# A change to a kernel

A Trainium2 kernel in Tile. Each change is traced through the code before it is run; then its result is given, and at the end why.

## The inputs

From the reference program:

~~~python
D_MODEL = 1024
BATCH = 1
SEQ = 256
DEPTH = 2
GRID_W = 64
CTX_LEN = 256
HEAD_DIM = 64
N_MIXERS = 4
GROUP_W = D_MODEL // N_MIXERS
HEADS = GROUP_W // HEAD_DIM
KV_HEADS_A = HEADS // 2
KV_HEADS_D = HEADS // 2
DIFF_DIM = HEAD_DIM // 2
WINDOW = 128
BLOCK_Q = 128
NA_ROWS = 8
NA_COLS = 16
ROPE_BASE = 10000.0
N_EXPERTS = 16
N_EXPERT_GROUPS = 4
EXPERTS_PER_GROUP = N_EXPERTS // N_EXPERT_GROUPS
TOP_K = 2
D_EXPERT = D_MODEL // 2
MOE_BLOCK = 256
ADA_CHUNKS = 6
EPS = 1e-6
NEG = -1e30
F32 = jnp.float32
COL_SIZES = (HEADS * HEAD_DIM, KV_HEADS_A * HEAD_DIM, KV_HEADS_A * HEAD_DIM,
             HEADS * HEAD_DIM, HEADS * HEAD_DIM, HEADS * HEAD_DIM,
             HEADS * 2 * DIFF_DIM, HEADS * 2 * DIFF_DIM, HEADS * HEAD_DIM,
             HEADS * HEAD_DIM, KV_HEADS_D * HEAD_DIM, KV_HEADS_D * HEAD_DIM)
D_IN = sum(COL_SIZES)
kernel_name = "hybrid_headgroup_diffusion_moe_trunk"
_drawn_inputs = setup_inputs
def setup_inputs(seed: int = 0) -> dict:
    key = jax.random.key(seed)
    ks = jax.random.split(key, 23)
    D = D_MODEL
    def nrm(k, shape, s):
        return jax.random.normal(k, shape, jnp.float32) * s
    def gain(k, shape):
        return 1.0 + 0.02 * jax.random.normal(k, shape, jnp.float32)
    return {
        "x": nrm(ks[0], (BATCH, SEQ, D), 1.0),
        "c": nrm(ks[1], (BATCH, D), 1.0),
        "ctx": nrm(ks[2], (BATCH, CTX_LEN, D), 1.0),
        "c_ctx": nrm(ks[3], (D,), 1.0),
        "ada_w": nrm(ks[4], (DEPTH, D, ADA_CHUNKS * D), 0.25 * D ** -0.5),
        "ada_b": nrm(ks[5], (DEPTH, ADA_CHUNKS * D), 0.02),
        "norm_mix_g": gain(ks[6], (DEPTH, D)),
        "norm_ffn_g": gain(ks[7], (DEPTH, D)),
        "w_in": nrm(ks[8], (DEPTH, D, D_IN), D ** -0.5),
        "qk_g_win": gain(ks[9], (DEPTH, 2, HEAD_DIM)),
        "qk_g_na": gain(ks[10], (DEPTH, 2, HEAD_DIM)),
        "qk_g_diff": gain(ks[11], (DEPTH, 2, DIFF_DIM)),
        "qk_g_gqa": gain(ks[12], (DEPTH, 2, HEAD_DIM)),
        "sink_win": nrm(ks[13], (DEPTH, HEADS), 0.5),
        "rpb_na": nrm(ks[14], (DEPTH, HEADS, 2 * NA_ROWS - 1, 2 * NA_COLS - 1), 0.1),
        "lambda_diff": nrm(ks[15], (DEPTH, 4, DIFF_DIM), 0.1),
        "out_gain": gain(ks[16], (DEPTH, D)),
        "w_out": nrm(ks[17], (DEPTH, D, D), D ** -0.5),
        "router_w": nrm(ks[18], (D, N_EXPERTS), D ** -0.5),
        "router_b": nrm(ks[19], (N_EXPERTS,), 0.01),
        "w_gate": nrm(ks[20], (DEPTH, N_EXPERTS, D, D_EXPERT), D ** -0.5),
        "w_up": nrm(ks[21], (DEPTH, N_EXPERTS, D, D_EXPERT), D ** -0.5),
        "w_down": nrm(ks[22], (DEPTH, N_EXPERTS, D_EXPERT, D), D_EXPERT ** -0.5),
    }
def setup_inputs(seed=0):
    import zlib
    import numpy as np
    out = dict(_drawn_inputs(seed))
    spreads = {}
    factors = {'norm_mix_g': 5.553,
     'norm_ffn_g': 3.436,
     'qk_g_win': 8.0,
     'qk_g_na': 8.0,
     'qk_g_diff': 8.0,
     'qk_g_gqa': 8.0,
     'sink_win': 8.0,
     'rpb_na': 6.792,
     'lambda_diff': 4.655,
     'out_gain': 8.0}
    for name, (base, spread) in spreads.items():
        noise = np.random.default_rng([zlib.crc32(name.encode()), seed]).standard_normal(out[name].shape)
        drawn = base * np.exp(spread * noise) if base else spread * noise
        out[name] = __import__('jax').numpy.asarray(drawn.astype(out[name].dtype))
    for name, factor in factors.items():
        out[name] = (out[name] * factor).astype(out[name].dtype)
    return out
~~~

## The kernel

This version passes the check below. Parts that the changes do not touch are left out, as marked.

~~~python
import math
from contextlib import ExitStack, nullcontext
import numpy as np
import concourse.bass as bass
import concourse.tile as tile
from concourse import mybir
from concourse.ap import dram_disjoint_views
from concourse.masks import make_identity
F32 = mybir.dt.float32
F32R = mybir.dt.float32r
F16 = mybir.dt.float16
BF16 = mybir.dt.bfloat16
I32 = mybir.dt.int32
AF = mybir.ActivationFunctionType
OP = mybir.AluOpType
AX = mybir.AxisListType
D = 1024
L = 2
# ... lines 19 to 21 left out
NE = 16
# ... lines 23 to 33 left out
RWN = 1176
# ... lines 35 to 41 left out
def body(tc, a, dbg=None):
    nc = tc.nc
    ctx = ExitStack()
    V, S, G, PE = nc.vector, nc.scalar, nc.gpsimd, nc.tensor
    def pool(name, bufs=1, space=None, stack=None, side=None):
        kw = {} if space is None else dict(space=space)
        if side is not None:
# ... lines 49 to 70 left out
    state = dict(emit=0, dma=None)
# ... lines 72 to 88 left out
    def stream(out, in_):
        with tc.issue_after(state["dma"]) if state["dma"] is not None else nullcontext():
            state["dma"] = nc.sync.dma_start(out, in_).ins
    def pump():
        while slots_free and state["emit"] < len(jobs):
            nm, view, src = jobs[state["emit"]]
# ... lines 95 to 100 left out
            tv = t.rearrange("p (k n) -> p k n", n=view)
            stream(tv, src.rearrange("(k p) n -> p k n", p=128))
            issued.append((nm, x, tv))
            state["emit"] += 1
# ... lines 105 to 128 left out
    for l in range(L):
# ... lines 130 to 135 left out
        for i, nm in enumerate(order):
# ... lines 137 to 143 left out
        for e in range(NE + 1):
            for hk in range(2):
                for nm in ("w_gate", "w_up"):
                    if e < NE:
# ... lines 148 to 166 left out
    V.tensor_scalar(e1, e1, 1.0, None, op0=OP.add)
# ... lines 168 to 170 left out
    def load_X(p, src, ts, dma):
        xx = p.tile([128, len(ts), D], F32, name=f"x{ts[0]}")
        for i, t in enumerate(ts):
# ... lines 174 to 178 left out
    identr = const.tile([128, 128], F32R, name="identr")
    V.tensor_copy(identr, ident)
    sel4 = const.tile([128, 16], F32, name="sel4")
    V.tensor_copy(sel4, ident[:, 0:16])
    for c in range(1, 4):
        V.tensor_add(sel4, sel4, ident[:, 32 * c:32 * c + 16])
    iot = const.tile([128, 128], F32, name="iot")
    G.iota(iot, pattern=[[1, 128]], base=0, channel_multiplier=0, allow_small_or_imprecise_dtypes=True)
    iot1 = const.tile([128, 128], F32, name="iot1")
    G.iota(iot1, pattern=[[1, 128]], base=1, channel_multiplier=0, allow_small_or_imprecise_dtypes=True)
    pcol = const.tile([128, 1], F32, name="pcol")
    G.iota(pcol, pattern=[[1, 1]], base=0, channel_multiplier=1, allow_small_or_imprecise_dtypes=True)
    mhalf = const.tile([128, 32], F32, name="mhalf")
    V.memset(mhalf, -0.5)
    def late_consts():
        C = {}
        C["upper"] = const.tile([128, 128], BF16, name="upper")
        V.tensor_scalar(C["upper"], iot, pcol, None, op0=OP.is_gt)
        C["ones_b"] = const.tile([128, 128], BF16, name="ones_b")
        V.memset(C["ones_b"], 1.0)
        C["ind2"] = const.tile([128, 2], F32, name="ind2")
        V.memset(C["ind2"], 0.0)
        for c in range(2):
            V.memset(C["ind2"][64 * c:64 * c + 64, c:c + 1], 1.0)
        C["sel"] = const.tile([128, 4, 128], F32, name="selm")
        C["selm"] = C["sel"][0:8]
        for i in range(4):
            for c in range(2):
                V.tensor_copy(C["selm"][:, i, 64 * c:64 * c + 64],
                              ident[0:8, 2 * i + c:2 * i + c + 1].to_broadcast([8, 64]))
        C["tri"] = tri.rearrange("p (t n) -> p t n", n=128)
        V.tensor_scalar(C["tri"][:, 0], iot, pcol, -NEG, op0=OP.is_gt, op1=OP.mult)
        V.tensor_scalar(C["tri"][:, 1], iot, pcol, -NEG, op0=OP.is_lt, op1=OP.mult)
        half = C["half"] = const.tile([128, 2], F32, name="half")
        V.tensor_scalar(half[:, 0:1], pcol, 64.0, None, op0=OP.is_ge)
        V.tensor_scalar(half[:, 1:2], pcol, 32.0, half[:, 0:1], op0=OP.is_ge, op1=OP.add)
        V.tensor_scalar(half[:, 1:2], pcol, 96.0, half[:, 1:2], op0=OP.is_ge, op1=OP.add)
        for nm, n, b in (("rep64", 64, 0), ("rep32", 32, 64)):
            C[nm] = const.tile([128, 128], F16, name=nm)
            V.memset(C[nm], 0.0)
            for c in range(128 // n):
                V.tensor_copy(C[nm][b:b + n, n * c:n * c + n], ident[b:b + n, b:b + n])
        C["offs"] = const.tile([128, 2], F32, name="offs")
        V.memset(C["offs"][:, 0:1], 1024.0)
        V.memset(C["offs"][:, 1:2], 2048.0)
# ... lines 224 to 230 stand in the diff
        C["tie"] = const.tile([128, 4, 4], F32, name="tie")
        V.memset(C["tie"], 0.0)
        for i in range(1, 4):
            V.memset(C["tie"][:, i, 0:i], -1.2e-38)
        C["rwp"] = rwp
        V.memset(C["rwp"], 0.0)
        V.tensor_copy(C["rwp"][:, :, 0:16], pkv("rw").rearrange("p (k e) -> p k e", e=16))
        return C
    def rsqrt(out, x, d, c=1.0):
        V.tensor_scalar(x, x, 1.0 / (d * c * c), EPS / (c * c), op0=OP.mult, op1=OP.add)
        state["pow"] = G.tensor_tensor(out, x, mhalf[:x.shape[0], :x.shape[1]], op=OP.pow).ins
    modT = [const.tile([128, 2, 32], F32, name=f"modT{l}") for l in range(L)]
    amd = dram.tile([32, 512], F32, name="amd")
    acur = {}
    def ada_step(scr):
        l, cg, k = ada_run.pop(0)
        if k == 0:
            acur["p"] = psum("ada")
            ab = acur["b"] = scr.tile([128, 512], F32, name="abr")
            G.memset(ab, 0.0)
            for s in range(2):
                nc.scalar.dma_start(ab[s:128:32], a["ada_b"][l, 2048 * cg:2048 * cg + 2048].rearrange("(c n) -> c n", c=4))
        pa, ab = acur["p"], acur["b"]
        w = next_w(f"ada{l}{cg}")
        for c in range(4):
            PE.matmul(pa[32 * c:32 * c + 32], lhsT=sc[:, k], rhs=w[:, 0, 512 * c:512 * c + 512],
                      start=k == 0, stop=k == 7)
        done_w()
        if k < 7:
            return
        V.tensor_add(ab, pa, ab)
        if cg:
            for s in range(2):
                r0 = ((l * 2 + cg - 1) * 2 + s) * 4
                nc.scalar.dma_start(amd[r0:r0 + 4], ab[s:128:32])
        pt = psum("tr").rearrange("p (q n) -> p q n", n=128)
        for q in range(4):
            PE.transpose(pt[:, q], ab[:, 128 * q:128 * q + 128], ident)
        c0, c1, d0 = ((0, 4, 0), (2, 4, 16), (0, 2, 24))[cg]
        for s in range(2):
            V.tensor_copy(modT[l][:, s, d0:d0 + 4 * (c1 - c0)].rearrange("p (c q) -> p c q", q=4),
                          pt[:, :, 32 * c0 + s:32 * c1:32].rearrange("p q c -> p c q"))
    def ada_block(j, scr):
        pa = psum(("ada", "o")[j % 2])
        with tc.high_priority(200):
# ... lines 276 to 316 left out
    def lambdas(l):
# ... lines 318 to 324 left out
        V.tensor_scalar(lamt[:, 3:4], lamt[:, 2:3], lam_init, -1.0, op0=OP.add, op1=OP.mult)
# ... lines 326 to 332 left out
    def make_hT(l, hTh, hTl, scr, ready):
        gs = small.tile([128, 2, 8], F32, name="gs", bufs=1)
        for s in range(2):
            xns = []
            for t in (2 * s, 2 * s + 1):
# ... lines 338 to 340 left out
                V.tensor_scalar(xn, X[t], r, None, op0=OP.mult)
                xns.append(xn)
            V.scalar_tensor_tensor(gs[:, s], modT[l][:, s, 8:16], 1.0, pkv("nmg")[:, 8 * l:8 * l + 8],
                                   op0=OP.add, op1=OP.mult)
# ... lines 345 to 379 left out
    def products(acc, hT, wp, t, ks, first=True, last=True):
        hh, hl = hT
        c = slice(128 * t, 128 * t + 128)
        for k in ks:
            for i, (lh, rh) in enumerate(((hh, 0), (hl, 0), (hh, 1))):
                PE.matmul(acc, lhsT=lh[:, k, c], rhs=wp[k // 2][:, rh, k % 2], start=first and k == 0 and i == 0,
                          stop=last and k == 7 and i == 2)
    def begin(hT, scr, ws):
# ... lines 388 to 390 left out
        def norm(t):
            r = stat(t, scr)
            xn = scr.tile([128, D], F32, name="xn", bufs=4)
            V.tensor_scalar(xn, X[t], r, None, op0=OP.mult)
# ... lines 395 to 399 left out
        for kp in range(4):
# ... lines 401 to 405 left out
            V.scalar_tensor_tensor(gs[:, :, o], modT[0][:, :, 8 + 2 * kp:10 + 2 * kp], 1.0,
                                   pkv("nmg")[:, o].unsqueeze(1).to_broadcast([128, 2, 2]), op0=OP.add, op1=OP.mult)
# ... lines 408 to 423 left out
        stream(rw, bass.AP(tensor=a["rows"].tensor, offset=a["rows"].offset, ap=[[0, 128], [1, RWN]]))
        stream(cn, a["cn"])
        return {nm: accs}
    class Mixer:
# ... lines 428 to 432 left out
        def project(self, nm, tiles, done):
            l = self.l
            begun = self.begun.pop(nm, None)
            if begun is None:
# ... lines 437 to 439 left out
            for i, t in enumerate(tiles):
                if begun is None:
# ... lines 442 to 447 left out
                if later is not None:
# ... lines 449 to 454 left out
        def heads(self, nm, g, nh, d, rope, isq, v=None):
# ... lines 456 to 463 left out
            def done(t, acc):
# ... lines 465 to 470 left out
                if v is not None:
# ... lines 472 to 474 left out
                with prefer(self.l, -150, -100):
# ... lines 476 to 488 left out
                    V.scalar_tensor_tensor(u3, u3, -1.0 if isq else 1.0, r.unsqueeze(2).to_broadcast([128, nh, d]),
                                           op0=OP.mult, op1=OP.mult)
# ... lines 491 to 533 left out
        def scores(self, key, unit_q, units_k, t, k0):
            s = psum("S")
            n = len(units_k)
            for i, uk in enumerate(units_k):
# ... lines 538 to 546 left out
        def soft(self, s, t, k0, key, h, z, scale=-1.0):
# ... lines 548 to 552 left out
            if key == "B" and lat:
# ... lines 554 to 556 left out
                V.scalar_tensor_tensor(b3, b3, -1.0, cn[:, 384:448].unsqueeze(1).to_broadcast([128, 4, 64]),
                                       op0=OP.mult, op1=OP.add)
# ... lines 559 to 561 left out
            if key == "A":
                sk = rwv("sink")[:, 4 * self.l + h:4 * self.l + h + 1]
                V.tensor_scalar(nm[:, 1:2], sk, -1.0, nm_, op0=OP.mult, op1=OP.min)
                nm_ = nm[:, 1:2]
            if scale != -1.0:
                V.tensor_scalar(nm[:, 1:2], nm_, -scale, None, op0=OP.mult)
# ... lines 568 to 574 left out
        def attend(self, key, st):
# ... lines 576 to 584 left out
            for j in range(2):
                PTs = [self.sm.tile([128, 4, 256], F32, name="PT", bufs=self.nPT) for _ in range(2)]
                for tt in range(2):
                    for c in range(2):
# ... lines 589 to 595 left out
                        else:
# ... lines 597 to 601 left out
                            V.scalar_tensor_tensor(lr[:, 1:2], lr[:, 1:2], z, lamt[:, 3:4], op0=OP.mult, op1=OP.mult)
                            V.scalar_tensor_tensor(p[:, k0:512], p2[:, k0:512], lr[:, 1:2], p[:, k0:512],
                                                   op0=OP.mult, op1=OP.add)
# ... lines 605 to 646 left out
            for j in range(2):
                V.scalar_tensor_tensor(y[:, j], oT[:, 256 * j:256 * j + 256],
                                       pkv("og")[:, 8 * l + c0 + j:8 * l + c0 + j + 1],
                                       rb[:, 256 * j:256 * j + 256], op0=OP.mult, op1=OP.mult)
        def out_pass(self, keys, w, ts, gate, scr, eng):
            for t in ts:
                for h in range(2):
                    acc = psum("mm")
                    kk = [(key, i) for key in keys for i in range(2)]
                    for n, (key, i) in enumerate(kk):
                        PE.matmul(acc, lhsT=self.yT[key][:, t // 2, i, 128 * (t % 2):128 * (t % 2) + 128],
                                  rhs=w[key][:, i, 512 * h:512 * h + 512], start=n == 0, stop=n == len(kk) - 1)
                    z = scr.tile([128, 512], F32, name="z", bufs=2)
                    V.tensor_mul(z, acc, gate[t // 2][:, 512 * h:512 * h + 512])
                    x = X[t][:, 512 * h:512 * h + 512]
                    eng.tensor_add(x, x, z)
                yield t
    h2d = [dram.tile([512 - 256 * l, D], F32, name=f"h2d{l}") for l in range(L)]
    yd = [dram.tile([1024 - 512 * l, D], F32, name=f"yd{l}") for l in range(L)]
    x1d = dram.tile([256, D], F32, name="x1d")
    class Moe:
        def __init__(self, l, tiles, pers, scr):
            self.l, self.tiles, self.scr = l, tiles, scr
            nt = self.nt = len(tiles)
            CAP = self.CAP = CAPS[l]
            self.posm = pers.tile([128, nt, NE], F32, name="posm")
            self.mx = pers.tile([128, 2], F32, name="mx")
            self.mxi = pers.tile([1, 1], I32, name="mxi")
            self.persistent(pers)
            self.score = scr.tile([128, nt, 16], F32, name="score")
            ns = nt // 2
            self.gs = pers.tile([128, ns, 8], F32, name="gs")
            self.rwm, self.cb = [], scr.tile([128, ns, 16], F32, name="cb")
            for s in range(ns):
                V.scalar_tensor_tensor(self.gs[:, s], modT[l][:, s, 24:32], 1.0, pkv("nfg")[:, 8 * l:8 * l + 8],
                                       op0=OP.add, op1=OP.mult)
                rwm = scr.tile([128, 8, 32], F32, name=f"rwm{s}")
                V.tensor_mul(rwm, C["rwp"], self.gs[:, s].unsqueeze(2).to_broadcast([128, 8, 32]))
                self.rwm.append(rwm)
                pc = psum("S")
                for k in range(8):
                    PE.matmul(pc[:16, 0:1], lhsT=C["rwp"][:, k, 0:16], rhs=modT[l][:, s, 16 + k:17 + k],
                              start=k == 0, stop=k == 7)
                cc = scr.tile([16, 128], F32, name="cc")
                V.tensor_copy(cc, pc[:16, 0:1].to_broadcast([16, 128]))
                pb = psum("S")
                PE.matmul(pb[:, 0:16], lhsT=cc, rhs=ident[0:16, 0:16], start=True, stop=True)
                V.tensor_copy(self.cb[:, s], pb[:, 0:16])
        def persistent(self, pers):
            nt, CAP = self.nt, self.CAP
            self.wts = pers.tile([128, nt, 2], F32, name="wts")
            self.idx_g = pers.tile([CAP, NE], I32, name="idxg")
            self.idx64 = pers.tile([128, NE], I32, name="idx64")
# ... lines 700 to 707 stand in the diff
            nc.scalar.dma_start(nfg, bass.AP(tensor=a["norm_ffn_g"].tensor, offset=a["norm_ffn_g"].offset + l * D,
                                             ap=[[0, 128], [1, D]]))
            for s in range(2):
                gb = self.gb[s] = scr.tile([128, D], F32, name=f"gb{s}")
                sb = self.sb[s] = scr.tile([128, D], F32, name=f"sb{s}")
                bcast(sb, l, s, 3)
                bcast(gb, l, s, 4)
                V.scalar_tensor_tensor(gb, gb, 1.0, nfg, op0=OP.add, op1=OP.mult)
        def keep(self, i, t, r):
            h2 = self.scr.tile([128, D], F32, name="h2", bufs=3)
            nc.scalar.activation(h2, X[t], AF.Copy, scale=r)
            G.tensor_tensor(h2, h2, self.gb[t // 2], op=OP.mult)
            G.tensor_tensor(h2, h2, self.sb[t // 2], op=OP.add)
            nc.sync.dma_start(h2d[self.l][128 * i:128 * i + 128], h2)
        def token_tile(self, t):
            l, scr, i = self.l, self.scr, self.tiles.index(t)
            s = t // 2
            r = stat(t, scr)
            xT = scr.tile([128, 8, 128], F32, name="h2T", bufs=1)
            for hk in range(2):
                pt = psum("tr").rearrange("p (q n) -> p q n", n=128)
                for k in range(4):
                    PE.transpose(pt[:, k], X[t][:, 512 * hk + 128 * k:512 * hk + 128 * k + 128], ident)
                evac(xT[:, 4 * hk:4 * hk + 4], pt, every=2)
            pl = psum("S")[:, 0:128]
            for j in range(2):
                for c in range(4):
                    PE.matmul(pl[32 * c:32 * c + 32], lhsT=self.rwm[s][:, 2 * c + j], rhs=xT[:, 2 * c + j],
                              start=j == 0, stop=j == 1)
            lg = scr.tile([128, 128], F32, name="lg", bufs=2)
            S.activation(lg, pl, AF.Copy)
            plt = psum("S")[:, 0:16]
            PE.matmul(plt, lhsT=lg, rhs=sel4, start=True, stop=True)
            V.scalar_tensor_tensor(self.score[:, i], plt, r, self.cb[:, s], op0=OP.mult, op1=OP.add)
            S.activation(self.score[:, i], self.score[:, i], AF.Exp, scale=-1.0)
            self.keep(i, t, r)
        def route(self):
            l, scr, nt, CAP = self.l, self.scr, self.nt, self.CAP
            n16 = 16 * nt
            posm, score = self.posm, self.score
            sf = score.rearrange("p t e -> p (t e)")
            V.tensor_scalar(sf, sf, 1.0, None, op0=OP.add)
            V.reciprocal(sf, sf)
            sel = scr.tile([128, nt, 16], F32, name="sel")
            V.tensor_add(sel, score, rwv("rb").unsqueeze(1).to_broadcast([128, nt, 16]))
            def rank(src, g, nm):
                d = scr.tile([128, 512], F32, name="z", bufs=2)[:, :nt * g * 16].rearrange("p (n i j) -> p n i j", i=4, j=4)
                V.tensor_sub(d, src.unsqueeze(2).to_broadcast([128, nt * g, 4, 4]),
                             src.unsqueeze(3).to_broadcast([128, nt * g, 4, 4]))
                V.tensor_tensor(d, d, C["tie"].unsqueeze(1).to_broadcast([128, nt * g, 4, 4]), op=OP.is_gt)
                rk = scr.tile([128, nt * g, 4], F32, name="r" + nm)
                V.tensor_reduce(rk, d, axis=AX.X, op=OP.add)
                return rk
            sel4 = sel.rearrange("p t (g x) -> p (t g) x", x=4)
            rk = rank(sel4, 4, "e")
            V.scalar_tensor_tensor(sel4, rk, 2.0, sel4, op0=OP.is_lt, op1=OP.mult)
            gsc = scr.tile([128, nt * 4], F32, name="gsc")
            V.tensor_reduce(gsc, sel4, axis=AX.X, op=OP.add)
            gr = rank(gsc.rearrange("p (t g) -> p t g", g=4), 1, "g").rearrange("p t g -> p (t g)")
            V.tensor_scalar(gr, gr, 0.0, None, op0=OP.is_equal)
            grb = gr.unsqueeze(2).to_broadcast([128, nt * 4, 4])
            Mb = scr.tile([128, nt, 16], BF16, name="Mb")
            M = scr.tile([128, nt, 16], F32, name="M")
            oh = scr.tile([128, 2, nt, 16], F32, name="oh")
            for o in (Mb, M):
                V.scalar_tensor_tensor(o.rearrange("p t (g x) -> p (t g) x", x=4), rk, 2.0, grb, op0=OP.is_lt, op1=OP.mult)
            if CAP > 64:
                m4, o4 = (o.rearrange("p t (g x) -> p (t g) x", x=4) for o in (M, oh[:, 1]))
                V.memset(o4[:, :, 0], 0.0)
                V.tensor_mul(o4[:, :, 1], m4[:, :, 0], m4[:, :, 1])
                V.tensor_tensor(o4[:, :, 2], m4[:, :, 2], m4[:, :, 3], op=OP.is_gt)
                V.tensor_copy(o4[:, :, 3], m4[:, :, 3])
                V.tensor_sub(oh[:, 0], M, oh[:, 1])
            pp = psum("S")
            for i in range(nt + 1):
                for j in range(min(i + 1, nt)):
                    PE.matmul(pp[:, 16 * i:16 * i + 16], lhsT=C["upper"] if i == j else C["ones_b"], rhs=Mb[:, j],
                              start=j == 0, stop=j == min(i, nt - 1))
            V.scalar_tensor_tensor(posm, pp[:, :n16].rearrange("p (t e) -> p t e", e=16), 1.0, M, op0=OP.add, op1=OP.mult)
            self.tables(oh, M, pp)
        def tables(self, oh, M, pp):
            nt, scr, score, idv = self.nt, self.scr, self.score, self.idv
# ... lines 790 to 796 stand in the diff
            def rest():
                V.tensor_mul(wv, oh, score.unsqueeze(1).to_broadcast([128, 2, nt, 16]))
                V.tensor_reduce(w2, wv, axis=AX.X, op=OP.add)
                V.tensor_add(wsum, w2[:, 0], w2[:, 1])
                V.reciprocal(wsum, wsum)
                V.tensor_mul(self.wts.rearrange("p t k -> p k t"), w2, wsum.unsqueeze(1).to_broadcast([128, 2, nt]))
                V.tensor_reduce(self.mx[:, 0:1], pp[:, n16:n16 + 16], axis=AX.X, op=OP.max)
                V.tensor_copy(self.mxi, self.mx[0:1, 0:1])
            self.rest = rest
        def slot_batch(self, e0, n):
            nt, CAP, scr = self.nt, self.CAP, self.p2
            c4 = slice(e0, e0 + n)
            pi = psum("o")
            for ee in range(n):
                self.slots(CAP, lambda i: self.posm[:, i, e0 + ee:e0 + ee + 1], lambda i: self.idv[:, i, e0 + ee],
                           pi[:CAP, 2 * ee:2 * ee + 2], scr)
            V.tensor_scalar(self.idx_g[:, c4], pi[:CAP, 0:2 * n:2], 1024.0, None, op0=OP.add)
            dd = scr.tile([128, 8], F16, name="dd", bufs=2)
            V.tensor_scalar(dd[:CAP, :n], pi[:CAP, 1:2 * n:2], 2048.0, None, op0=OP.add)
            pr = psum("S")
            PE.matmul(pr[:, 0:n], lhsT=C["rep64"][:CAP], rhs=dd[:CAP, :n], start=True, stop=True)
            V.tensor_scalar(self.idx64[:, c4], pr[:, 0:n], 2.0, C["half"][:, 0:1], op0=OP.mult, op1=OP.add)
            if CAP > 64:
# ... lines 820 to 826 stand in the diff
            self.gsl = []
            for i in range(2):
                gt = t4k.tile([128, D], F32, name="t4k", bufs=4)
                G.memset(gt, 0.0)
                self.gsl.append(gt)
                self.gather(gt[:self.CAP], self.idx_g[:, i:i + 1])
        def slots(self, n, pos_ap, idv_ap, p_i, scr):
            nt = self.nt
            for i in range(nt):
                o_ = scr.tile([128, 128], F16, name="ohs", bufs=4)
                V.tensor_scalar(o_[:, :n], iot1[:, :n], pos_ap(i), None, op0=OP.is_equal)
                PE.matmul(p_i, lhsT=o_[:, :n], rhs=idv_ap(i), start=i == 0, stop=i == nt - 1)
        def gather(self, gt, ix):
            G.indirect_dma_start(out=gt, out_offset=None, in_=h2d[self.l][:, :],
# ... lines 841 to 850 stand in the diff
                pt = psum("tr").rearrange("p (q n) -> p q n", n=128)
                for k in range(4):
                    PE.transpose(pt[:, k, :n], gt[:n, 512 * hk + 128 * k:512 * hk + 128 * k + 128], ident[:n, :n])
                evac(xT[:, 4 * hk:4 * hk + 4], pt[:, :, :n], every=2)
            return xT
        def tokens(self, e):
            xT = self.to_xT(self.gsl[e % 2], self.CAP)
            if e == 0:
                self.slot_batch(2, 2)
            if e + 2 < NE:
                self.gather(self.gsl[e % 2][:self.CAP], self.idx_g[:, e + 2:e + 3])
            return xT
        def first(self, e, between=None):
            l, CAP = self.l, self.CAP
            xT = self.xt.pop(e)
            pa = psum("mm")
            pb = psum(("ada", "o")[e % 2]) if CAP > 64 else None
            for hk in range(2):
                w = [next_w(f"e{l}"), next_w(f"e{l}")]
                for k in range(4):
                    for c in range(2):
                        PE.matmul(pa[64 * c:64 * c + 64], lhsT=xT[:, 4 * hk + k, 0:64], rhs=w[c][:, k],
                                  start=hk == 0 and k == 0, stop=hk == 1 and k == 3)
                if CAP > 64:
                    for k in range(4):
                        for c in range(4):
                            PE.matmul(pb[32 * c:32 * c + 32, 0:256], lhsT=xT[:, 4 * hk + k, 64:96],
                                      rhs=w[c // 2][:, k, 256 * (c % 2):256 * (c % 2) + 256],
                                      start=hk == 0 and k == 0, stop=hk == 1 and k == 3)
                done_w(2)
                if hk == 0 and between is not None:
                    between()
            return pa, pb
        def tk(self):
            t = t4k.tile([128, D], F32, name="t4k", bufs=4)
            self.sg2 = t[64:128, 0:256]
            return t[0:64, 0:512], t[0:64, 512:1024]
        def wide(self):
            t = t4k.tile([128, D], F32, name="t4k", bufs=4)
            return t[:, 0:512], t[:, 512:1024]
        def hidden(self, pa, pb):
            p2 = self.p2
            sg, h = self.tk()
            S.activation(sg, pa[0:64], AF.Silu)
            V.tensor_mul(h, sg, pa[64:128])
            pt = psum("tr").rearrange("p (q n) -> p q n", n=64)
            n = 4
            for k in range(4):
                PE.transpose(pt[:, k], h[:, 128 * k:128 * k + 128], ident[0:64, 0:64])
            if pb is not None:
                h2 = p2.tile([64, 256], F32, name="hh2", bufs=2)
                S.activation(self.sg2, pb[0:64, 0:256], AF.Silu)
                V.tensor_mul(h2, self.sg2, pb[64:128, 0:256])
                for k in range(2):
                    PE.transpose(pt[:, 4 + k], h2[:, 128 * k:128 * k + 128], ident[0:64, 0:64])
                n = 6
            hT = p2.tile([128, 8 if self.CAP > 64 else 4, 64], F32, name="hT", bufs=2 if self.CAP > 64 else 1)
            S.activation(hT[:, :n], pt[:, :n], AF.Copy)
            self.hT = hT
        def second(self, e):
            l, hT = self.l, self.hT
            py = psum("S")
            py2 = psum("S") if self.CAP > 64 else None
            for hf in range(2):
                wd = next_w(f"e{l}")
                for g in range(2):
                    f = 2 * hf + g
                    for c in range(2):
                        PE.matmul(py[64 * c:64 * c + 64], lhsT=hT[:, f], rhs=wd[:, g, 512 * c:512 * c + 512],
                                  start=f == 0, stop=f == 3)
                if py2 is not None:
                    for g in range(2):
                        f = 2 * hf + g
                        for c in range(4):
                            PE.matmul(py2[32 * c:32 * c + 32, 0:256],
                                      lhsT=hT[:, 4 + f % 2, 32 * (f // 2):32 * (f // 2) + 32],
                                      rhs=wd[:, g, 256 * c:256 * c + 256], start=f == 0, stop=f == 3)
                done_w()
            self.store(e, py, py2)
        def gates(self, e):
            g = self.p2.tile([128, 768], F32, name="gsel", bufs=2)
            for i, h in ((0, slice(0, 512)), (1, slice(512, 768)))[:2 if self.CAP > 64 else 1]:
                S.activation(g[:, h], self.g5[1][:, h], AF.Copy, scale=self.isl[:, i, 1, e:e + 1])
                V.scalar_tensor_tensor(g[:, h], self.g5[0][:, h], self.isl[:, i, 0, e:e + 1], g[:, h],
                                       op0=OP.mult, op1=OP.add)
            return g
        def store(self, e, py, py2):
            p2 = self.p2
            g = self.gates(e)
            y = p2.tile([128, 512], F32, name="y", bufs=2)
            V.tensor_mul(y, py, g[:, 0:512])
# ... lines 942 to 949 stand in the diff
            self.fetch(0)
            p = self.first(0, lambda: self.fetch(1))
            for e in range(NE):
                if e % 4 == 0 and e + 4 < NE:
                    self.slot_batch(e + 4, 4)
                q = self.next(e, p)
                self.second(e)
# ... lines 957 to 963 stand in the diff
                self.xt[e] = self.tokens(e)
        def next(self, e, p):
            def between():
                self.hidden(*p)
                self.fetch(e + 2)
            if e + 1 < NE:
                return self.first(e + 1, between)
            self.hidden(*p)
        def overflow(self):
            l, nt, CAP, p2 = self.l, self.nt, self.CAP, self.p2
            state["dma"] = None
            v = nc.values_load(self.mxi[:1, :1], min_val=0, max_val=512)
            with tc.If(v > CAP):
                ecol = p2.tile([128, 1], F32, name="ecol")
                V.memset(ecol, 0.0)
                with tc.For_i(0, NE, 1) as ei:
                    eq = p2.tile([128, 16], F32, name="eq")
                    V.tensor_scalar(eq, iot[:, 0:16], ecol, None, op0=OP.is_equal)
                    V.tensor_scalar(ecol, ecol, 1.0, None, op0=OP.add)
                    pe_ = p2.tile([128, nt, 16], F32, name="pe_")
                    eqb = eq.unsqueeze(1).to_broadcast([128, nt, 16])
                    V.tensor_mul(pe_, self.posm, eqb)
                    pos = p2.tile([128, nt], F32, name="pos")
                    V.tensor_reduce(pos, pe_, axis=AX.X, op=OP.add)
                    idc = p2.tile([128, nt, 2], F16, name="idc")
                    for k in range(2):
                        V.tensor_mul(pe_, self.idv[:, :, :, k], eqb)
                        idf = p2.tile([128, nt], F32, name="idf")
                        V.tensor_reduce(idf, pe_, axis=AX.X, op=OP.add)
                        V.tensor_copy(idc[:, :, k], idf)
                    for b in range(-(-(128 * nt - CAP) // 128)):
                        posb = p2.tile([128, nt], F32, name="posb")
                        V.tensor_scalar(posb, pos, -float(CAP + 128 * b), None, op0=OP.add)
                        pi = psum("o")
                        self.slots(128, lambda i: posb[:, i:i + 1], lambda i: idc[:, i], pi[:, 0:2], p2)
                        ix = p2.tile([128, 2], I32, name="ix")
                        V.tensor_add(ix, pi[:, 0:2], C["offs"])
                        self.gather(self.gsl[0], ix[:, 0:1])
                        y = self.general(ei, self.to_xT(self.gsl[0], 128))
# ... lines 1003 to 1009 stand in the diff
                                r = mod_row(l, s, 5) + c
                                nc.sync.dma_start(g, amd[r:r + 1].to_broadcast([128, 512]))
                                if s:
                                    V.scalar_tensor_tensor(z, g, ms, z, op0=OP.mult, op1=OP.add)
                                else:
                                    V.tensor_scalar(z, g, ms, None, op0=OP.mult)
                            V.tensor_mul(y[:, h], y[:, h], z)
                        self.scatter(ix[:, 1:2], y, 1)
        def general(self, ei, xT):
            l, p2 = self.l, self.p2
            pgs = []
            for nm in ("w_gate", "w_up"):
                pg = psum("mm")
                for k in range(8):
                    wk = p2.tile([128, 1, 512], F32, name="wk", bufs=2)
                    nc.sync.dma_start(wk, a[nm][l, bass.ds(ei, 1), 128 * k:128 * k + 128].rearrange("e p n -> p e n"))
                    PE.matmul(pg, lhsT=xT[:, k], rhs=wk[:, 0], start=k == 0, stop=k == 7)
                pgs.append(pg)
            sg, h = self.wide()
            S.activation(sg, pgs[0], AF.Silu)
            V.tensor_mul(h, sg, pgs[1])
            pt = psum("tr").rearrange("p (q n) -> p q n", n=128)
            for k in range(4):
                PE.transpose(pt[:, k], h[:, 128 * k:128 * k + 128], ident)
            hT = p2.tile([128, 4, 128], F32, name="hT", bufs=2)
            S.activation(hT, pt, AF.Copy)
            y = p2.tile([128, D], F32, name="yo")
            for hf in range(2):
                py = psum("S")
                for f in range(4):
                    wk = p2.tile([128, 1, 512], F32, name="wk", bufs=2)
                    nc.sync.dma_start(wk, a["w_down"][l, bass.ds(ei, 1), 128 * f:128 * f + 128,
                                                      512 * hf:512 * hf + 512].rearrange("e p n -> p e n"))
# ... lines 1043 to 1051 stand in the diff
                yy[0] = self.early[t]
# ... lines 1053 to 1060 stand in the diff
    class MoeOnChip(Moe):
        def persistent(self, pers):
            self.tw = pers.tile([128, self.nt, NE, 2], F32, name="tw")
            self.ms = pers.tile([128, self.nt, NE], F32, name="ms")
            self.cnt = pers.tile([128, NE], F32, name="cnt")
            self.wsum = pers.tile([128, self.nt], F32, name="wsum")
            self.h2s = {}
        def keep(self, i, t, r):
            hi, lo = self.h2s[i] = [t4k.tile([128, D], F32R, name="t4k", bufs=4) for _ in range(2)]
            S.activation(hi, X[t], AF.Copy, scale=r)
            if i == 0:
                V.scalar_tensor_tensor(lo, X[t], r, hi.bitcast(F32), op0=OP.mult, op1=OP.subtract)
                return
            for c in range(2):
                h = slice(512 * c, 512 * c + 512)
                z = self.scr.tile([128, 512], F32, name="zn", bufs=2)
                G.tensor_scalar(z, X[t][:, h], r, None, op0=OP.mult)
                G.tensor_sub(lo[:, h], z, hi[:, h].bitcast(F32))
        def modulated(self, xT, px, d):
            sc, sh = self.gs[:, 0, d:d + 1], modT[self.l][:, 0, 16 + d:17 + d]
            if d % 2:
                V.tensor_scalar(xT, px, sc, sh, op0=OP.mult, op1=OP.add)
            else:
                S.activation(xT, px, AF.Identity, bias=sh, scale=sc)
        def tables(self, oh, M, pp):
            nt, scr, tw = self.nt, self.scr, self.tw
            n16 = 16 * nt
            ms, wsum = self.ms, self.wsum
            for t in range(nt):
                G.tensor_scalar(tw[:, t, :, 0], iot[:, 0:16], 0.0, C["tok"][:, t:t + 1], op0=OP.mult, op1=OP.add)
            V.tensor_mul(ms, M, self.score)
            V.tensor_copy(self.cnt, pp[:, n16:n16 + 16])
            def rest():
                V.tensor_reduce(wsum, ms, axis=AX.X, op=OP.add)
                V.reciprocal(wsum, wsum)
                V.tensor_mul(tw[:, :, :, 1], ms, wsum.unsqueeze(2).to_broadcast([128, nt, 16]))
                V.tensor_reduce(self.mx[:, 0:1], self.cnt, axis=AX.X, op=OP.max)
                V.tensor_copy(self.mxi, self.mx[0:1, 0:1])
            self.rest = rest
        def batch(self, e0):
            p2, nt, n = self.p2, self.nt, 4
            OH = []
            for t in range(nt):
                o = p2.tile([128, n, 2, 64], F32R, name=f"OH{t}")
                V.tensor_tensor(o, iot1[:, 0:64].unsqueeze(1).unsqueeze(1).to_broadcast([128, n, 2, 64]),
                                self.posm[:, t, e0:e0 + n].unsqueeze(2).unsqueeze(3).to_broadcast([128, n, 2, 64]),
# ... lines 1107 to 1121 left out
            self.OH, self.last = OH, mm.ins
# ... lines 1123 to 1141 left out
        def store(self, e, py, py2):
# ... lines 1143 to 1149 left out
            V.scalar_tensor_tensor(y, py, sw[:, 1:2], self.gate, op0=OP.mult, op1=OP.mult)
# ... lines 1151 to 1154 left out
            def add():
                for t in range(nt):
                    for c in range(2):
                        PE.matmul(self.acc[t, c], lhsT=oT[:, t], rhs=ys[:, c], start=False, stop=e == NE - 1)
            self.todo.append(add)
        def experts(self, p2):
# ... lines 1161 to 1167 left out
            with tc.issue_after(self.last):
# ... lines 1169 to 1173 left out
            for e in range(NE):
                q = self.next(e, p)
                if e % 4 == 2 and e + 2 < NE:
# ... lines 1177 to 1180 left out
                if e % 4 == 2 and e + 2 < NE:
# ... lines 1182 to 1199 left out
        def overflow(self):
            nt, CAP, p2 = self.nt, self.CAP, self.p2
            state["dma"] = None
            v = nc.values_load(self.mxi[:1, :1], min_val=0, max_val=512)
            with tc.If(v > CAP):
                ecol = p2.tile([128, 1], F32, name="ecol")
                V.memset(ecol, 0.0)
                with tc.For_i(0, NE, 1) as ei:
# ... lines 1208 to 1213 left out
                    for k, src in enumerate((self.posm, self.tw[:, :, :, 1])):
                        V.tensor_mul(pe_, src, eqb)
                        V.tensor_reduce(pos[:, :, k], pe_, axis=AX.X, op=OP.add)
                    for b in range(-(-(128 * nt - CAP) // 128)):
# ... lines 1218 to 1232 left out
                        for t in range(nt):
                            V.tensor_scalar(OH[t], OH[t], pos[:, t, 1:2], None, op0=OP.mult)
# ... lines 1235 to 1251 left out
    C = {}
    for l in range(L):
# ... lines 1254 to 1286 left out
        for g, g1 in zip(GROUPS, GROUPS[1:]):
            m.chunks(g)
            with tc.issue_after(state["pow"]):
# ... lines 1290 to 1295 left out
        dma = stream if NC[l] else nc.scalar.dma_start
# ... lines 1297 to 1383 left out
def _layout(i):
# ... lines 1385 to 1398 left out
    rows = np.zeros((RWN,), np.float32)
    for l in range(2):
        rows[448 * l:448 * l + 448] = np.concatenate([
            g["qk_g_win"][l].ravel(), g["qk_g_gqa"][l].ravel(), g["qk_g_diff"][l].ravel(), g["qk_g_na"][l].ravel()])
    rows[896:904] = g["sink_win"].ravel()
    rows[904:920] = g["router_b"]
    rows[920:1176] = g["lambda_diff"].ravel()
    o["rows"] = rows
# ... lines 1407 to 1434 left out
_NAMES = ["xc", "pk", "rows", "cn", "rpbt", "ada_w", "ada_b", "w_in", "w_out", "norm_ffn_g", "w_gate", "w_up", "w_down"]
# ... lines 1436 to 1451 left out
~~~

## The check

Each version is built for the chip and then run in the instruction-level simulator with its race detector on. The run must end, and the outputs must be finite and agree with the reference within bounds. A version can fail by a data race, a semaphore race, a deadlock, NaN or inf, wrong values, a read of memory that it has not written, or a refusal by the build. The simulator fills memory that was never written with NaN and refuses most reads of bytes that still belong to an earlier tile. Tile gives a tile its slot at its first write; tiles of one tag take their slots in the order in which the code first writes them, while other ready work may be reordered; a deadlock over slots is found when the kernel is built.

## Change 1, to the kernel above

~~~diff
--- before.py
+++ after.py
@@ -224,7 +224,7 @@
         C["tid"] = const.tile([128, 4, 2], F32, name="tid")
         for t in range(4):
             V.tensor_scalar(C["tid"][:, t, 0:1], pcol, 128.0 * t - 1024.0, None, op0=OP.add)
-            V.tensor_scalar(C["tid"][:, t, 1:2], C["tid"][:, t, 0:1], 256.0 * (t // 2) - 1024.0, None, op0=OP.add)
+            V.tensor_scalar(C["tid"][:, t, 1:2], C["tid"][:, t, 0:1], 256.0 * (3 - 4 * (t // 2)) - 1024.0, None, op0=OP.add)
         C["tok"] = const.tile([128, 2], F32, name="tok")
         for t in range(2):
             V.tensor_scalar(C["tok"][:, t:t + 1], pcol, 128.0 * t, None, op0=OP.add)
@@ -700,8 +700,7 @@
             self.idx32 = pers.tile([128, NE], I32, name="idx32") if CAP > 64 else None
             self.idv = pers.tile([128, nt, NE, 2], F16, name="idv")
             self.isl = pers.tile([128, 2, 2, NE], F32, name="isl")
-            self.ydv = dram_disjoint_views(yd[self.l][:, :], 2 * NE + 1)
-            self.ydr = self.ydv[2 * NE]
+            self.ydv = dram_disjoint_views(yd[self.l][:, :], 2 * NE)
             self.gb, self.sb = {}, {}
             l, scr = self.l, self.scr
             nfg = scr.tile([128, D], F32, name="h2", bufs=3)
@@ -790,7 +789,7 @@
             n16 = 16 * nt
             tb = C["tid"][:, 0:nt].unsqueeze(2).to_broadcast([128, nt, 16, 2])
             V.tensor_copy(idv[:, :, :, 0], tb[:, :, :, 0])
-            V.scalar_tensor_tensor(idv[:, :, :, 1], oh[:, 1], 256.0, tb[:, :, :, 1], op0=OP.mult, op1=OP.add)
+            V.scalar_tensor_tensor(idv[:, :, :, 1], oh[:, 1], -256.0, tb[:, :, :, 1], op0=OP.mult, op1=OP.add)
             wv = scr.tile([128, 2, nt, 16], F32, name="wv")
             w2 = scr.tile([128, 2, nt], F32, name="w2")
             wsum = scr.tile([128, nt], F32, name="wsum")
@@ -820,7 +819,7 @@
                 PE.matmul(pr[:, 8:8 + n], lhsT=C["rep32"][:CAP], rhs=dd[:CAP, :n], start=True, stop=True)
                 V.tensor_scalar(self.idx32[:, c4], pr[:, 8:8 + n], 4.0, C["half"][:, 1:2], op0=OP.mult, op1=OP.add)
             for i in range(2 if CAP > 64 else 1):
-                for s, op in enumerate((OP.is_lt, OP.is_ge)):
+                for s, op in enumerate((OP.is_ge, OP.is_lt)):
                     V.tensor_scalar(self.isl[:, i, s, c4], pr[:, 8 * i:8 * i + n], 512.0, None, op0=op)
         def start(self):
             self.slot_batch(0, 2)
@@ -841,10 +840,12 @@
                                  in_offset=bass.IndirectOffsetOnAxis(ap=ix, axis=0),
                                  bounds_check=128 * self.nt - 1, oob_is_err=False)
         def scatter(self, ix, y, parts, view=None):
-            yo = yd[self.l] if view is None else self.ydv[view]
+            yo, n = (yd[self.l] if view is None else self.ydv[view]), 256 * self.nt
+            if view is not None and view >= 2 * NE - 2:
+                yo, n = yo[:768], 768
             G.indirect_dma_start(out=yo.rearrange("r (h n) -> (r h) n", h=parts),
                                  out_offset=bass.IndirectOffsetOnAxis(ap=ix, axis=0),
-                                 in_=y, in_offset=None, bounds_check=256 * self.nt * parts - 1, oob_is_err=False)
+                                 in_=y, in_offset=None, bounds_check=n * parts - 1, oob_is_err=False)
         def to_xT(self, gt, n):
             xT = self.p2.tile([128, 8, 128], F32, name="xT", bufs=2)[:, :, :n]
             for hk in range(2):
@@ -942,8 +943,8 @@
             self.scatter(self.idx64[:, e:e + 1], y, 2, 2 * e)
             if py2 is not None:
                 y2 = p2.tile([128, 256], F32, name="y2", bufs=2)
-                V.tensor_mul(y2, py2[:, 0:256], g[:, 512:768])
-                self.scatter(self.idx32[:, e:e + 1], y2, 4, None if e == NE - 2 else 2 * e + 1)
+                state["y"] = V.tensor_mul(y2, py2[:, 0:256], g[:, 512:768]).ins
+                self.scatter(self.idx32[:, e:e + 1], y2, 4, 2 * e + 1)
         def experts(self, p2):
             self.p2, self.xt = p2, {}
             self.start()
@@ -957,7 +958,7 @@
                 if e == NE - 2:
                     self.early = {t: t4k.tile([128, D], F32, name="t4k", bufs=4) for t in range(2)}
                     for t in range(2):
-                        nc.sync.dma_start(self.early[t], self.rows(self.ydr, t, 0))
+                        nc.sync.dma_start(self.early[t], self.rows(t, 0))
                 p = q
         def fetch(self, e):
             if e < NE:
@@ -1003,7 +1004,7 @@
                         for c in range(2):
                             h = slice(512 * c, 512 * c + 512)
                             z = p2.tile([128, 512], F32, name="y", bufs=2)
-                            for s, op in enumerate((OP.is_lt, OP.is_ge)):
+                            for s, op in enumerate((OP.is_ge, OP.is_lt)):
                                 ms = p2.tile([128, 1], F32, name="ms")
                                 V.tensor_scalar(ms, ix[:, 1:2], 512.0, None, op0=op)
                                 g = p2.tile([128, 512], F32, name="wk", bufs=2)
@@ -1043,9 +1044,9 @@
                     PE.matmul(py, lhsT=hT[:, f], rhs=wk[:, 0], start=f == 0, stop=f == 3)
                 V.tensor_copy(y[:, 512 * hf:512 * hf + 512], py)
             return y
-        def rows(self, y, t, k):
-            r = 512 * (t // 2) + 256 * k + 128 * (t % 2)
-            return y[r:r + 128]
+        def rows(self, t, k):
+            r = 512 * (1 - t // 2) + 256 * (1 - k) + 128 * (t % 2)
+            return yd[self.l][r:r + 128]
         def combine(self, t, scr):
             yy = {}
             if t in self.early:
@@ -1053,8 +1054,9 @@
             for k in range(2):
                 if k not in yy:
                     yy[k] = scr.tile([128, D], F32, name="yy", bufs=6)
-                    stream(yy[k], self.rows(yd[self.l], t, k))
+                    stream(yy[k], self.rows(t, k))
             for k in range(2):
+              with tc.issue_after(state["y"]):
                 V.scalar_tensor_tensor(X[t], yy[k], self.wts[:, t, k:k + 1], X[t], op0=OP.mult, op1=OP.add)
             if t < 2:
                 nc.sync.dma_start(x1d[128 * t:128 * t + 128], X[t])
~~~

### Trace

1. The diff, hunk by hunk.
 - `C["tid"][:, t, 1:2]`: the additive constant becomes `256.0 * (3 - 4 * (t // 2)) - 1024.0`.
 - `persistent`: 32 disjoint views of `yd` instead of 33; `self.ydr` is gone.
 - `tables`: the factor on `oh[:, 1]` becomes -256.
 - `slot_batch`: the `isl` comparisons swap.
 - `scatter`: views 30 and 31 are cut to 768 rows, with a matching bound.
 - `store`: `state["y"]` is recorded, and e = 14 uses view 29 instead of the whole tensor.
 - `experts`: the early loads read `self.rows(t, 0)`.
 - `overflow`: the comparisons swap.
 - `rows`: a new formula that reads `yd[self.l]` directly.
 - `combine`: new `rows` calls, and an issue edge after `state["y"]`.

2. Destination rows before the change. `tid0 = p + 128t - 1024`, and `tid1 = tid0 + 256(t//2) - 1024`. `slot_batch` adds 2048, so row = p + 128t + 256(t//2) + 256k, with k = 1 where `oh[:, 1]` is 1. The old `rows` gives 512(t//2) + 256k + 128(t%2). For t = 0, 1, 2, 3 and k = 0 both give 0, 128, 512, 640. They agree. `tid` goes by list position and `rows` by tile number, so this agreement also shows that the position equals t in layer 0.

3. Destination rows after the change, with row = p + 128t + 256(3 - 4(t//2)) - 256k.
 - t = 0: 768 + p for k = 0, 512 + p for k = 1.
 - t = 1: 896 + p and 640 + p.
 - t = 2: 256 - 256 = 0, so p for k = 0 and p - 256 for k = 1.
 - t = 3: 384 - 256 = 128, so p + 128 and p - 128.

4. Rows that are read: 512(1 - t//2) + 256(1 - k) + 128(t%2).
 - t = 0: 768 and 512, a match. t = 1: 896 and 640, a match.
 - t = 2: 256 and 0. t = 3: 384 and 128.
 For t = 2 and 3 each written row is 256 below the row that is read. A match would need 768 - 768(t//2), a factor of 3 where the code has 4.

5. Could another term restore the 256? The constant is added to `C["tid"][:, t, 0:1]`, which already holds 128t. `tables` copies column 0 unchanged and combines column 1 only with `oh`. `V.tensor_scalar(dd[:CAP, :n], pi[:CAP, 1:2 * n:2], 2048.0, ...)` adds one constant for every tile. `idx64` is 2·row + half and `idx32` is 4·row + quarter. Nothing tile-dependent remains, so the mismatch stands.

6. Who writes rows 256 to 511 of `yd[0]`? t = 0 and 1 write 512 to 1023. t = 2 and 3 with k = 0 write 0 to 255. With k = 1 the rows are -256 to -1, so `idx64` runs from -512 to -1. Whether a negative index is dropped, or counted from the end of the tensor, the Trainium skill does not say. Either treatment leaves 256 to 511 unwritten. Empty slots give dd = 2048 and `idx64` of 4096 or more, above the bound of 2047, and are dropped. The overflow path uses the same `idv` with `C["offs"]` and lands on the same rows. No printed line initialises `yd`.

7. Precision of the k = 1 entries. `idv` is F16, exact for whole numbers only up to 2048 in size. For t = 2 the stored value is p - 2304, so odd p rounds as well. That adds damage to rows already misplaced. For t = 0 and 1 the range is -1536 to -1281, which is exact.

8. Does the early load miss contributions? `oh[:, 1]` marks the higher-numbered chosen expert of a group: o4[1] = m0·m1, o4[2] = m2 > m3, o4[3] = m3. Expert 15 is the fourth of its group, so its contributions are always k = 1. For t < 2 those lie in rows 512 to 767, and for t ≥ 2 they are below 512. The early loads read 768 to 1023, complete after e = 14 if no expert exceeds `CAP`. `if view is not None and view >= 2 * NE - 2` selects 2·15 = 30 and 31, exactly expert 15, and `n` = 768 gives bounds of 1535 and 3071 for 2 and 4 parts. That cut is consistent.

9. Is the early load ordered after scatters 0 to 29? It reads the parent `yd`, while the scatters use views. The passing `combine` also reads the parent after view scatters 30 and 31, with no later whole-tensor scatter outside the runtime `If`, so a parent read has to be tracked against the views. The slice to 768 shares no bytes with the early read, so it can run beside expert 15.

10. Gate selection. `is_ge` 512 now yields s = 0, and t < 2 lands at 512 and above; t = 2 and 3 land below and take s = 1. Both places swap alike. The misplaced rows still have the right gate, since negative values are below 512.

11. `state["y"]` is the VectorE multiply of the last `py2`, recorded when `CAP > 64`. The `combine` edge holds later VectorE instructions behind an earlier one on the same queue, and no cycle appears in the printed lines. The 14-space `with` under a 12-space `for` parses. Operands keep their dtypes and memories. No use of `ydr` remains in printed code.

12. What the reader sees. `combine(2)` streams rows 256 to 383 into `yy[0]`, then `V.scalar_tensor_tensor(X[t], yy[k], self.wts[...], X[t], ...)` multiplies and adds them. Never-written DRAM holds NaN, and NaN times a weight stays NaN, so X[2] turns NaN. X[3] follows from rows 384 to 511. The k = 1 reads of rows 0 to 255 pick up k = 0 data, merely wrong by comparison. Layer 1 would then take its context from NaN.

13. Ranking. The unwritten rows are met on every schedule and for every routing. The simulator might name the negative scatter index or the unwritten read itself, which is the neighbouring outcome G. With `oob_is_err=False` and NaN-filled memory, the expected first symptom is NaN in X[2] and X[3]. Ordering faults were not found. The forecast is failure by NaN.

Verdict before the run: it produces NaN or inf (chance of passing: 3 in 100).

### Result

The version produced NaN or inf.

~~~text
NonfiniteError: yd0_108 has 131072 nan elements, 100%
~~~

## Trying a fix

Steps 4 and 6 found this fault. The 131072 NaN elements, 100% of a read of `yd0_108`, are one 128 × 1024 tile from unwritten rows 256 to 511. Factor 4 must become 3 in `C["tid"]`, which feeds both the batch and overflow scatters; `rows` already suits the early loads.

~~~diff
--- before.py
+++ after.py
@@ -225,5 +225,5 @@
         for t in range(4):
             V.tensor_scalar(C["tid"][:, t, 0:1], pcol, 128.0 * t - 1024.0, None, op0=OP.add)
-            V.tensor_scalar(C["tid"][:, t, 1:2], C["tid"][:, t, 0:1], 256.0 * (3 - 4 * (t // 2)) - 1024.0, None, op0=OP.add)
+            V.tensor_scalar(C["tid"][:, t, 1:2], C["tid"][:, t, 0:1], 256.0 * (3 - 3 * (t // 2)) - 1024.0, None, op0=OP.add)
         C["tok"] = const.tile([128, 2], F32, name="tok")
         for t in range(2):
~~~

Written rows for k = 0 become 768, 896, 256 and 384 plus p, and for k = 1 they are 256 lower, exactly what `rows` reads. Stored values span -2048 to -1025, exact in F16. No space or instruction is added. The remaining risk is a race: the early loads read the parent `yd` while view scatters 30 and 31 run, though their 768-row cut keeps the bytes apart. Chance of passing: 88 in 100.

The patched version passed the check.

The pass confirms that the rows written and the rows read now agree for this check's inputs; the patched version was not run on a chip. It cures the fault and gives up nothing: the remap, the 768-row cut and the early loads all stay. No race showed between those loads and scatters 30 and 31. The overflow route may not have been taken, and no run tested the `combine` edge alone.

## Why change 1 failed

The deciding rule, that the row scattered must be the row read back, comes from the code. Before the change the term `256.0 * (t // 2)` met it, since it matched the old `rows` for all four tiles. A chip would be harmed as well (not run): it would combine whatever the unwritten rows hold, and the k = 1 reads of t = 2 and 3 would take k = 0 results.

The trace in hindsight. The forecast was right; steps 3, 4 and 6 decided it. Step 13 is false in "the expected first symptom is NaN in X[2] and X[3]": the message names the source of the read, before any X.

Step 12's "Layer 1 would then take its context from NaN" rests on left-out lines. Step 9's "has to be tracked against the views" is a guess about the builder. The patched version keeps those parent reads, so its pass settles that doubt for the simulator only.

Step 7's F16 rounding is real, and has the same source as the misplaced rows: for t = 2 and 3 with k = 1 the values exceed 2048 in size. In the patched version the lowest value is -2048, which is exact.

To carry over. When a change remaps scattered rows, tabulate the row written and the row read for every tile and both values of k, and check that every row read has a writer. Where the indices pass through F16, check also that each stored value is exact in F16: every whole number up to 2048 in size is, and just above that only the even ones are.
